# A change to a kernel

A Trainium2 kernel in raw Bass. Each change is traced through the code before it is run; then its result is given, and at the end why.

## The inputs

From the reference program:

~~~python
D_MODEL = 1024
BATCH = 1
SEQ = 512
DEPTH = 2
DEC_BATCH = 8
DEC_SEQ = 4
PAST_LEN = 4096
PAGE_SIZE = 128
MIX_WIDTH = D_MODEL
H_GLA = 4
DV_GLA = (MIX_WIDTH // 2) // H_GLA
DK_GLA = DV_GLA // 2
GATE_RANK = 16
GATE_TEMP = 16.0
H_RET = 4
DK_RET = (MIX_WIDTH // 2) // H_RET
DV_RET = DK_RET
D_FF = ((8 * D_MODEL // 3 + 127) // 128) * 128
CHUNK = 64
ROPE_BASE = 10000.0
EPS = 1e-6
PROJ_SIZES = (H_GLA * DK_GLA, H_GLA * DK_GLA, H_GLA * DV_GLA, H_GLA * DV_GLA, GATE_RANK,
              H_RET * DK_RET, H_RET * DK_RET, H_RET * DV_RET, H_RET * DV_RET)
PROJ_COLS = sum(PROJ_SIZES)
kernel_name = "hymba_gla_retnet_macaron_step"
_drawn_inputs = setup_inputs
def setup_inputs(seed: int = 0) -> dict:
    key = jax.random.key(seed)
    ks = jax.random.split(key, 16)
    f = jnp.float32
    nrm = lambda k, shape, s: jax.random.normal(k, shape, f) * s
    return {
        "x_prompt": nrm(ks[0], (BATCH, SEQ, D_MODEL), 1.0),
        "x_sample": nrm(ks[1], (DEC_BATCH, DEC_SEQ, D_MODEL), 1.0),
        "state_gla": nrm(ks[2], (DEPTH, DEC_BATCH, H_GLA, DK_GLA, DV_GLA), 2.0),
        "state_ret": nrm(ks[3], (DEPTH, DEC_BATCH, H_RET, DK_RET, DV_RET), 2.0),
        "norm_g": 1.0 + nrm(ks[4], (DEPTH, 6, D_MODEL), 0.05),
        "w1_gu": nrm(ks[5], (DEPTH, D_MODEL, 2 * D_FF), D_MODEL ** -0.5),
        "w1_down": nrm(ks[6], (DEPTH, D_FF, D_MODEL), D_FF ** -0.5),
        "w2_gu": nrm(ks[7], (DEPTH, D_MODEL, 2 * D_FF), D_MODEL ** -0.5),
        "w2_down": nrm(ks[8], (DEPTH, D_FF, D_MODEL), D_FF ** -0.5),
        "w_in": nrm(ks[9], (DEPTH, D_MODEL, PROJ_COLS), D_MODEL ** -0.5),
        "w_a2": nrm(ks[10], (DEPTH, GATE_RANK, H_GLA * DK_GLA), GATE_RANK ** -0.5),
        "b_a": nrm(ks[11], (DEPTH, H_GLA * DK_GLA), 0.1),
        "gn_gla": 1.0 + nrm(ks[12], (DEPTH, H_GLA * DV_GLA), 0.05),
        "gn_ret": 1.0 + nrm(ks[13], (DEPTH, H_RET * DV_RET), 0.05),
        "w_out": nrm(ks[14], (DEPTH, MIX_WIDTH, D_MODEL), MIX_WIDTH ** -0.5),
    }
def setup_inputs(seed=0):
    import zlib
    import numpy as np
    out = dict(_drawn_inputs(seed))
    spreads = {}
    factors = {}
    for name, (base, spread) in spreads.items():
        noise = np.random.default_rng([zlib.crc32(name.encode()), seed]).standard_normal(out[name].shape)
        drawn = base * np.exp(spread * noise) if base else spread * noise
        out[name] = __import__('jax').numpy.asarray(drawn.astype(out[name].dtype))
    for name, factor in factors.items():
        out[name] = (out[name] * factor).astype(out[name].dtype)
    return out
~~~

## The kernel

This version passes the check below. Parts that the changes do not touch are left out, as marked.

~~~python
from contextlib import ExitStack
import concourse.bass as bass
from concourse import mybir
F32 = mybir.dt.float32
F32R = mybir.dt.float32r
U8 = mybir.dt.uint8
ALU = mybir.AluOpType
ACT = mybir.ActivationFunctionType
AX = mybir.AxisListType
P = 128
EPS = 1e-6
LN_EXP = "natural_log_exp_and_others"
# ... lines 13 to 16 left out
CH = 128
LEVELS = (64, 32, 16, 8, 4, 2, 1)
PLAIN_GROUPS = 3
TERM_INPUTS = (4, 5, 6, 0, 1, 2, 3)
C_ORDER = ("c11", "u2", "u3", "u4_c22", "c12", "c21")
class Signal:
    def __init__(self, sem, per_layer):
        self.sem, self.per = sem, per_layer
    def at(self, l, i):
        return l * self.per + (i + 1)
def const_layout(HR, T, TS, NS):
    cols, at = {}, 0
    for name, n in (("ident", P), ("ones", P), ("eps", 1), ("k_decay", HR), ("k_decay_s", HR), ("decay_mask_s", HR * TS),
                    ("batch_mask", NS), ("cos", T), ("sin", T), ("decay_mask", HR * CH), ("q_decay", HR * CH),
                    ("scan_keep", T)):
        cols[name] = (at, at + n)
        at += n
    return cols, at
def trunk_kernel(nc, x_prompt, x_sample, state_gla, state_ret, norm_g, w1_gu, w1_down, w2_gu, w2_down,
                 w_in, w_a2, b_a, gn_gla, gn_ret, w_out, consts, masks,
                 y_prompt, y_sample, gla_p, ret_p, gla_s, ret_s, gammas):
    DEPTH, NS, HG, DKG, DV = state_gla.shape
    HR, DKR = state_ret.shape[2:4]
    TP, D = x_prompt.shape[1:]
    DS = x_sample.shape[1]
    TS = NS * DS
    T = TP + TS
    HALF = T // 2
    TA = 2 * CH
    TOK = (slice(0, TA), slice(TA, T))
    KD = D // P
# ... lines 48 to 53 left out
    QT = HG * DKG // P
    NN = norm_g.shape[1]
    DOWN_KT = [(KF + UNITS - 1 - u) // UNITS for u in range(UNITS)]
# ... lines 57 to 81 left out
    TILE0 = 2 * PLAIN_GROUPS
    NPAIR = KF - TILE0
    TH = T // 2
    KH = KD // 2
    NTERM = len(TERM_INPUTS)
    FIRST_HIGH = 4
    LATE = (NTERM - FIRST_HIGH) * KH
# ... lines 89 to 103 left out
    S = NCH
# ... lines 105 to 119 left out
    with ExitStack() as ctx:
        def sb(name, shape, dt=F32):
            return ctx.enter_context(nc.sbuf_tensor(name, shape, dt))
# ... lines 123 to 131 left out
            return out
        x = sb("x", [P, KD, T])
        raw = sb("raw", [P, UNITS, UNIT_KT, P])
        w_hi = sb("w_hi", [P, SPLIT_SLOTS, UNIT_KT // 2, P], F32R)
        w_lo = sb("w_lo", [P, SPLIT_SLOTS, UNIT_KT // 2, P], F32R)
        TAB0 = cc["cos"][0]
        cst = sb("cst", [P, TAB0])
        late_hi, late_lo = overlay(("late_hi", [P, 2, KH, P], F32R), ("late_lo", [P, 3, KH, P], F32R))
        tab = sb("tab", [P, consts.shape[1] - TAB0])
        msk = sb("msk", [P, masks.shape[1]], U8)
        rstd_pre = sb("rstd_pre", [P, T])
        acc = sb("acc", [P, T])
        low_away, = overlay(("low_away", [P, T], F32R))
        sq = sb("sq", [P, 2, T])
        tmp = sb("tmp", [P, 2, T])
        vecs = sb("vecs", [P, NV])
        chunk_decay = sb("chunk_decay", [P, QT, NCH + NS])
        last_hi, = overlay(("last_hi", [P, KH, P], F32R))
        s_gla = sb("s_gla", [P, 2, 2, QT, DV])
        a_raw = sb("a_raw", [P, KD, GR])
        a_w = sb("a_w", [P, KD, 2 * GR], F32R)
        xs_hi, xs_lo = overlay(("xs_hi", [P, KD, T], F32R), ("xs_lo", [P, KD, T], F32R))
        y, = overlay(("y", [P, KD, T], F32))
        _, held = overlay(("ahead_of_held", [P, KD * T], F32), ("held", [P, HELD, 2, P], F32R))
        ret_state, gla_state, v_gla_s, v_split, k_split = overlay(
            ("ret_state", [P, HR, NS, DV], F32), ("gla_state", [P, QT, NS, DV], F32),
            ("v_gla_s", [TS, HG, P], F32), ("v_split", [P, HA, P], F32R),
            ("k_split", [P, HR * P + QT * P], F32R))
        _, v_spread, k_spread = overlay(
# ... lines 161 to 166 stand in the diff
        _, xn = overlay(("ahead_of_xn", [P, (KF + 9) * T], F32), ("xn", [P, 4, KH, TH], F32))
        x_tok, vec_rows, mask_rows = overlay(("x_tok", [P, NCH + 1, D], F32), ("vec_rows", [P, P], F32),
                                             ("mask_rows", [P, masks.shape[1]], F32))
        y_tok, = overlay(("y_tok", [P, NCH + 1, D], F32))
        (qk_a, b_cum, e_buf, k_lvl, _, q_dec, k_dec, v_t, g_t, q_r, k_r, a_gla, a_gla_s, a_ret_s,
         w_a2_sb) = overlay(
            ("qk_a", [P, 2 * QT, T], F32), ("b_cum", [P, QT, T], F32), ("e_buf", [P, QT, T], F32),
            ("k_lvl", [P, QT, T], F32), ("spare", [P, QT, HALF], F32),
            ("q_dec", [P, QT, T], F32),
            ("k_dec", [P, QT, T], F32),
            ("v_t", [P, HA, T], F32),
            ("g_t", [P, HA, T], F32),
            ("q_r", [P, HR, T], F32), ("k_r", [P, HR, T], F32),
            ("a_gla", [P, 2, NCH, 2, CH], F32),
            ("a_gla_s", [TS, 2, 2, TS], F32), ("a_ret_s", [TS, HR, TS], F32),
            ("w_a2_sb", [2 * GR, QT * P], F32))
        v_tok, k_tok, a_ret, s_ret, o_tok, rms, v_ret_s = overlay(
            ("v_tok", [P, 2, HA, P], F32),
# ... lines 185 to 198 left out
        sb("h_place", [P, 2 * KF * T])
# ... lines 200 to 204 left out
        ps = ctx.enter_context(nc.psum_tensor("ps", [P, 8, 512], F32))
        ps_row = ps.rearrange("p b c -> p (b c)")
        def pair(i):
            at = 2 * i * 512 + 512 - TA
            return ps_row[:, at:at + T]
# ... lines 210 to 219 left out
        kept, u_2, u_3 = rstd_pre[:, 0:TH], acc[:, 0:TH], acc[:, TH:T]
# ... lines 221 to 251 left out
        gate_scaled, up_scaled = sig("gate_scaled", 2 * TILE0), sig("up_scaled", 2 * TILE0)
        gate_silu, h_prod = sig("gate_silu", 2 * TILE0), sig("h_prod", 2 * TILE0)
        xn_ready, t_ready = sig("xn_ready", 2 * KD), sig("t_ready", 2 * 4)
        xb_high, xb_ready = sig("xb_high", 2 * NTERM), sig("xb_ready", 2 * NTERM)
# ... lines 256 to 293 left out
        def wait(eng, signal, l, i):
            eng.wait_ge(signal.sem, signal.at(l, i))
# ... lines 296 to 314 left out
        def sum_place(n, i):
            return ps[:, SUM_BANK[min(n, 2)][i], :].rearrange("p (k m) -> p k m", k=KH)
# ... lines 317 to 322 left out
                wait(eng, outer_ready, l, f * len(POOL_LOWS) + POOL_LOWS.index((n, j)))
            else:
                wait(eng, inner_ready, l, f * len(DVE_LOWS) + DVE_LOWS.index((n, j)))
        def wait_sum(eng, l, f, n, i):
            wait(eng, sum_ready, l, (f * NPAIR + n) * 4 + SUM_ORDER[min(n, 2)].index(i))
        def wait_c(eng, l, f, n, which):
            wait(eng, c_ready, l, (f * NPAIR + n) * len(C_ORDER) + C_ORDER.index(which))
        def wait_slot(eng, l, f, n, j):
            if n:
                wait_done(eng, l, f, n - 1, j)
            elif j < SPLIT_SLOTS:
                eng.wait_ge(split_used[j], 2 * plain_end(l, f) + 1)
            elif (l, f) != (0, 0):
                wait_done(eng, l, f - 1, NPAIR - 1, j)
        def term_source(n, j):
            gate, up = 2 * (n % 2), 2 * (n % 2) + 1
            for i, term in SUM_TERM.items():
                if term == j:
                    return sum_place(n, i)
# ... lines 342 to 347 stand in the diff
            eng.wait_ge(sent_away, 16 * ((2 * l + f) * NAWAY + t - AWAY0 + 1))
        def wait_in_tile(eng, l, t):
            wait_unit(eng, l * GROUPS + (WIN + (t - 1) // UNITS), (t - 1) % UNITS)
        def y_buf(q):
            return y_out if q == 1 else y
        held_ends = [sum(DOWN_KT[:u + 1]) * 2 * P for u in HELD_UNITS]
        needs = [min(n for n, end in enumerate(held_ends) if end >= min((k + 1) * T, held_ends[-1])) for k in range(KD)]
        HELD_PLACE = {k: n for k, n in enumerate(needs) if k == 0 or n != needs[k - 1]}
        STATS_BEHIND = {(l, q): (l, q - 1) if q else (l - 1, 2) for l in range(DEPTH) for q in range(3) if l or q}
        def wait_x(eng, l, q, a, k):
            if l == 0 and q == 0:
                eng.wait_ge(x_ready.sem, a * (KP + 1) + k // 2 + 1)
            else:
                eng.wait_ge(x_ready.sem, X0 + (l * 3 + q - 1) * 2 * KP + a * KP + k // 2 + 1)
        THIRD_OWN, LAST_OWN = {2: w_third}, {2: w_third, 3: w_fourth}
        def weight_place(u, half, k0, n, keep, own=None):
            if own is not None:
                return own[:, k0:k0 + n, 0, :], own[:, k0:k0 + n, 1, :]
            if keep:
                at = sum(DOWN_KT[:u]) + k0
                return held[:, at:at + n, 0, :], held[:, at:at + n, 1, :]
# ... lines 369 to 379 left out
        def _(sp):
# ... lines 381 to 392 left out
            def load_next(l, f, n, e, w_gu, w_down):
# ... lines 394 to 396 left out
                elif e == 0:
# ... lines 398 to 401 left out
                if n < NPAIR:
                    col = (TILE0 + n) * P + e * FF
# ... lines 404 to 413 left out
            def fetch(l, f, part):
                wait_done(sp, l, f, NPAIR - 1, part)
                t0, t1 = AWAY0 + part * KH, min(AWAY0 + (part + 1) * KH, AWAY1)
# ... lines 417 to 419 left out
            def ffn(l, f, w_gu, w_down):
# ... lines 421 to 427 left out
                for n in range(NPAIR):
                    load_next(l, f, n + 2, 1, w_gu, w_down)
                    if AWAY0 <= TILE0 + n - 1 < AWAY1:
                        send_away(l, f, TILE0 + n - 1)
# ... lines 432 to 471 left out
        def _(pool):
# ... lines 473 to 475 left out
            def group(g, kts, order=UNIT_ORDER, keep=(), own={}):
                for i, (u, half) in enumerate(order):
# ... lines 478 to 480 left out
                    pool.tensor_tensor(lo, raw[:, u, k0:k0 + n, :], hi.bitcast(F32), ALU.subtract)\
# ... lines 482 to 488 left out
            def mask_queries(l):
# ... lines 490 to 496 left out
                for n, src, dst in ((QT, q_dec, q_gla_s), (HR, q_r, q_ret_s)):
                    for b0, nb in ((0, NS - 1), (NS - 1, 1)):
                        t0, at, step_ = TP + b0 * DS, b0 * (TS + DS), (TS + DS if nb > 1 else DS)
                        scale = q_decay if n == HR else ones[:, 0:n * DS].rearrange("p (h b t) -> p h b t", h=n, b=1)
                        o = pool.tensor_tensor(
                            dst[:, :, at:at + nb * step_].rearrange("p h (b t) -> p h b t", b=nb)[:, :, :, 0:DS],
# ... lines 503 to 505 left out
            def term_low(l, f, n, j):
                wait_high(pool, l, f, n, j)
                pool.tensor_tensor(term_lo[j], term_source(n, j), term_hi[j].bitcast(F32), ALU.subtract)\
                    .then_inc(outer_ready.sem, 1)
            for l in range(DEPTH):
                for f in range(2):
# ... lines 512 to 514 left out
                    for n, j in POOL_LOWS:
                        if j == 6 and n + 1 < NPAIR:
                            wait_sum(pool, l, f, n + 1, 1)
                        elif j == 6:
                            wait(pool, h_ready, l, f * KF + TILE0 + n - 1)
                        elif (n, j) == (1, 0):
                            wait(pool, h_ready, l, f * KF + TILE0 - 1)
# ... lines 522 to 525 left out
                    if f == 0:
                        wait(pool, a_high, l, 0)
                        pool.tensor_tensor(a_w[:, :, GR:2 * GR], a_raw[:, :, :], a_w[:, :, 0:GR].bitcast(F32),
                                           ALU.subtract).then_inc(a_split.sem, 1)
# ... lines 530 to 537 left out
        def _(pe):
# ... lines 539 to 567 left out
                mm.then_inc(pre_sum.sem, 1)
            def up_chunk(g, par):
                for j in range(2):
                    unit(g, 2 * par + j, KD, xs_hi, xs_lo, 0, 4 * par + 2 * j, True, True)
            def late_sums(n, j):
                return [(n, SUM_TERM[i]) for i, bank in SUM_BANK[min(n, 2)].items() if bank == j and SUM_TERM[i] > j]
            def pair_terms(l, f, n):
                i = f * NPAIR + n
                for j, c_ in enumerate(TERM_INPUTS):
                    wait_term(pe, l, f, n, j)
                    if n == 0:
                        wait(pe, xb_ready, l, f * NTERM + j)
                        if j in (0, 4):
                            wait(pe, up_scaled, l, f * TILE0 + TILE0 - 2 + j // 4)
                    elif j == 0:
                        wait(pe, kept_ready, l, i - 1)
                    else:
                        wait_c(pe, l, f, n - 1, ("c11", "u2", "u4_c22", "u3", "c12", "c21")[j - 1])
                    for m, t in late_sums(n, j):
# ... lines 587 to 593 stand in the diff
                for d in (2 * j, 2 * j + 1):
                    for c_ in range(2 * a, 2 * a + 2):
                        at = (d % 2 * 2 + c_ % 2) * P
                        mm = pe.transpose(ps[:, TURN_BANKS[a][j], at:at + P], x_tok[:, c_, d * P:(d + 1) * P], ident)
                mm.then_inc(x_turned, 1)
            def turn_others():
                pe.wait_ge(sample_loaded, 16)
                pe.wait_ge(vec_ready, 1)
                for d in range(KD):
                    mm = pe.transpose(ps[:, 1, d * TS:(d + 1) * TS], x_tok[0:TS, NCH, d * P:(d + 1) * P], ident[0:TS, 0:TS])
                mm.then_inc(x_turned, 1)
                for c_ in range(NCH // 2, NCH):
                    pe.wait_ge(x_loaded[c_], 16)
                pe.wait_ge(x_ready.sem, KP)
                for j in range(KP):
                    turn_inputs(j, 1)
            def first_three(l, q, g0):
                for a in range(2):
                    for half, k0, n in half_units(KD):
# ... lines 613 to 635 left out
            def ffn(l, f):
# ... lines 637 to 639 left out
                elif l == 0:
# ... lines 641 to 644 left out
                for i in range(1, PLAIN_GROUPS):
                    for par in range(2):
                        wait(pe, up_scaled, l, f * TILE0 + 2 * i + par - 2)
# ... lines 648 to 651 left out
                def wait_h(k):
                    if not AWAY0 <= k < AWAY1:
                        wait(pe, h_ready, l, f * KF + k)
                    elif (k - AWAY0) % KH == 0:
                        pe.wait_ge(fetched[(k - AWAY0) // KH], 16 * (2 * l + f + 1))
# ... lines 657 to 727 left out
            def level_scores(l, n):
# ... lines 729 to 734 left out
                for c_ in range(NCH):
                    for hh in range(QT):
                        at = (c_ * QT + hh) * (CH // 2)
                        for p in range(2):
                            rows = slice(p * DKG, (p + 1) * DKG)
                            mm = pe.matmul(ps[:, 4 + 2 * (n % 2) + p, at:at + CH // 2],
# ... lines 741 to 761 left out
            def turn(l, c_):
# ... lines 763 to 767 left out
                elif c_ == 1:
                    wait(pe, o_normed, l, 0)
                elif c_ == 2:
# ... lines 771 to 794 left out
            def scores(l, c_):
# ... lines 796 to 811 left out
                for h in range(HG):
                    q, p = h // 2, h % 2
                    at = (HR + q) * P + p * DKG
                    mm = pe.matmul(ps[p * DKG:(p + 1) * DKG, b0 + 3, (QT + q) * DV:(QT + q + 1) * DV],
                                   k_tok[:, at:at + DKG], v_tok[:, c_ % 2, h, :], start=True, stop=True)
# ... lines 817 to 899 left out
            def step(l, kind, c_):
                if kind == "turn":
                    turn(l, c_)
                elif kind == "scores":
# ... lines 904 to 1031 left out
        def _(act):
            def pre_high(l, q, a, k):
                wait_x(act, l, q, a, k)
                act.activation(xs_hi[:, k, TOK[a]], x[:, k, TOK[a]], ACT.Copy, scale=gain(l, 2 * q, k))\
# ... lines 1036 to 1045 left out
            def split_high(g, u, kts, halves_of=(0, 1), keep=False, own=None):
                for half in halves_of:
# ... lines 1048 to 1053 left out
                    act.activation(hi, raw[:, u, k0:k0 + n, :], ACT.Copy).then_inc(hi_split, 1)
# ... lines 1055 to 1061 left out
            def pre_norm(l, q, first=0):
# ... lines 1063 to 1073 left out
                    split_high(g, 2, FULL_KT, own=w_third)
                for k in range(KD):
                    pre_high(l, q, 1, k)
                    if k % 4 == 3:
                        pre_square(l, q, k // 2 - 1)
                        pre_square(l, q, k // 2)
                split_high(g, 3, FULL_KT)
                if q != 1:
                    split_high(g + 1, 0, FULL_KT)
                if q == 0:
                    act.dma_start(a_raw[:, :, :], w_in[l, :, A_LO:A_LO + GR].rearrange("(k p) m -> p k m", p=P))\
                        .then_inc(a_loaded, 16)
                elif q == 1:
                    for i in range(2):
                        act.dma_start(w_a2_sb[i * GR:(i + 1) * GR, :], w_a2[l]).then_inc(w_a2_loaded, 16)
                wait(act, pre_sum, l, q)
                for cols, place in STATS_PLACE:
                    o = act.activation(rstd_pre[:, cols], place, ACT.Ln, bias=eps, scale=1.0 / D)
                o.then_inc(pre_log.sem, 1)
# ... lines 1093 to 1102 stand in the diff
                    wait_pair(act, l, f, n, 2 * (n % 2))
                elif j == 6:
                    wait_pair(act, l, f, n, 2 * (n % 2) + 1)
                else:
                    wait_sum(act, l, f, n, 3 if j == 4 else 4)
                wait_slot(act, l, f, n, j)
                act.activation(term_hi[j], term_source(n, j), ACT.Copy).then_inc(term_high.sem, 1)
            def xb_split(l, f, c_):
                if c_ in (4, 5):
                    wait(act, xn_ready, l, f * KD + (KH - 1 if c_ == 4 else KD - 1))
# ... lines 1113 to 1121 stand in the diff
                    wait_c(act, l, f, n - 1, "u2")
                else:
                    wait(act, up_scaled, l, f * TILE0 + TILE0 - 1)
                act.activation(kept, ps[:, 0, 0:TH], ACT.Copy).then_inc(kept_ready.sem, 1)
            def silu_pair(l, f, n):
                wait_c(act, l, f, n, "c12")
                act.activation(tmp[:, 0, :], tmp[:, 0, :], ACT.Silu).then_inc(pair_silu.sem, 1)
            def pair_high(l, f, n):
                wait(act, h_made, l, f * NPAIR + n)
                act.activation(h_hi[:, TILE0 + n, :], tmp[:, 1, :], ACT.Copy).then_inc(hh_ready.sem, 1)
            def down_split(l, f, u, half):
                wait_done(act, l, f, NPAIR - 1, split_slot(u, half))
                split_high(l * GROUPS + DOWN[f], u, DOWN_KT, (half,))
            def pair_window(l, f, n):
                more = n + 1 < NPAIR
                if n:
                    term_split(l, f, n, 6)
# ... lines 1139 to 1145 stand in the diff
                    plain_tile(l, f, TILE0 - 1)
                    xb_split(l, f, 2)
                    plain_high(l, f, TILE0 - 1)
                    xb_split(l, f, 3)
                if more:
                    for j in range(6):
                        term_split(l, f, n + 1, j)
                else:
                    for u, half in UNIT_ORDER[0:4]:
                        down_split(l, f, u, half)
                silu_pair(l, f, n)
            def up(l, f):
                act.preload_act_table(ACT.Silu)
                g = l * GROUPS + UP[f]
# ... lines 1160 to 1173 stand in the diff
                    pair_window(l, f, n)
                pair_high(l, f, NPAIR - 1)
                for u in (2, 3):
                    split_high(l * GROUPS + DOWN[f], u, DOWN_KT)
            def first_units(l, q, units):
                if q == 2 and l == DEPTH - 1:
                    return
                g = first_group(l + q // 2, (q + 1) % 3)
                for u, half in units:
                    split_high(g, u, FULL_KT, (half,))
            def split_before(l, q, g0, m):
                if q != 1:
                    split_high(g0 + m + 1, 0, DOWN_KT, keep=(m + 2 == KD))
                    split_high(g0 + m + 1, 1, DOWN_KT, (0,), keep=(m + 2 == KD))
                elif m + 2 == KD - 1:
                    split_high(g0 + (m + 2) // UNITS, (m + 2) % UNITS, FULL_KT, (0,), own=w_fourth)
            def split_behind(l, q, g0, m):
                if q != 1:
                    split_high(g0 + m + 1, 1, DOWN_KT, (1,), keep=(m + 2 == KD))
                    split_high(g0 + m + 1, 2, DOWN_KT, keep=(m + 2 == KD))
                    split_high(g0 + m + 1, 3, DOWN_KT)
                elif m + 2 < KD - 1:
                    split_high(g0 + (m + 2) // UNITS, (m + 2) % UNITS, FULL_KT, own=w_third if m + 2 == KD - 2 else None)
                elif m + 2 < KD:
                    split_high(g0 + (m + 2) // UNITS, (m + 2) % UNITS, FULL_KT, (1,), own=w_fourth)
            def evict(l, q, m, cols=slice(0, T)):
# ... lines 1200 to 1203 left out
                act.activation(y_buf(q)[:, m, cols], tile, ACT.Copy, scale=post_gain(l, q, m))\
                    .then_inc(y_read.sem, 1)
            def post_norm(l, q, g0, last_unit, after_tile=None):
                if q != 1:
                    act.preload_act_table_set(LN_EXP)
                if q == 0:
                    act.wait_ge(a_loaded, l * 16 + 16)
                    act.activation(a_w[:, :, 0:GR], a_raw[:, :, :], ACT.Copy).then_inc(a_high.sem, 1)
# ... lines 1212 to 1251 left out
            def swap_halves(l, t):
# ... lines 1253 to 1257 left out
                act.activation(tmp[0:hd, 1, :], src[hd:2 * hd, :], ACT.Copy)
                act.activation(tmp[hd:2 * hd, 1, :], src[0:hd, :], ACT.Copy).then_inc(swapped.sem, 1)
            def act_step(l, kind, c_):
                n, b0 = 2 if c_ == S else HA, BANK0[c_]
                if kind == "turn":
# ... lines 1263 to 1267 left out
                    for i in range(2):
                        act.activation(v_tok[:, c_ % 2, 4 * i:4 * i + 4, :],
                                       ps[:, b0 + i, :].rearrange("p (h v) -> p h v", v=DV), ACT.Copy)
                    act.activation(k_tok[:, KR:KR + KG], ps[:, b0 + 3, 0:KG], ACT.Copy).then_inc(v_tok_ready.sem, 1)
                elif kind == "squares":
# ... lines 1273 to 1279 left out
                elif kind == "root":
# ... lines 1281 to 1288 left out
            def copy_first(l):
                wait(act, o_turned, l, 0)
                for a in range(2):
                    o = act.activation(v_t[:, 4 * a:4 * a + 4, 0:CH],
                                       ps[:, BACK_BANKS[0][a], :].rearrange("p (h t) -> p h t", t=CH), ACT.Copy)
                o.then_inc(first_copied.sem, 1)
            def take_sample(l, part):
                wait(act, turned, l, S + part)
                bank = ps[:, BANK0[S] + part, :].rearrange("p (h v) -> p h v", v=DV)
                act.activation((v_gla_s, v_ret_s)[part][:, :, :], bank[0:TS], ACT.Copy)
                act.activation(v_split[:, HG * part:HG * part + HG, :], bank, ACT.Copy).then_inc(v_high.sem, 1)
            def take_sample_keys(l):
                act.activation(k_split[:, KR:KR + KG], ps[:, BANK0[S] + 3, 0:KG], ACT.Copy)
                wait(act, k_decayed, l, 0)
                act.activation(k_split[:, 0:KR], tmp[:, 0, 0:KR], ACT.Copy).then_inc(k_high.sem, 1)
# ... lines 1304 to 1311 left out
            def high_outputs(l, part):
# ... lines 1313 to 1315 left out
                for h in range(HA):
                    act.activation(o_hi[:, h, CONV[part]], v_t[:, h, CONV[part]], ACT.Copy, scale=head_gain(l, h))\
# ... lines 1318 to 1321 left out
            def store_sample_state(l, i):
# ... lines 1323 to 1327 left out
                elif h % 2:
# ... lines 1329 to 1339 left out
            act.activation(vecs[:, :], ps[:, 0, 0:NV], ACT.Copy).then_inc(vec_ready, 1)
            act.wait_ge(vec_ready, 1)
            for l in range(DEPTH):
                for n in (1, 5):
                    g = vecs[:, (l * NN + n) * KD:(l * NN + n + 1) * KD]
                    act.activation(g, g, ACT.Copy, scale=0.5).then_inc(vec_ready, 1)
# ... lines 1346 to 1412 left out
            for n, (chunks, half) in enumerate(((range(0, 2), 0), (range(0, 2), 1), (range(2, 4), 0))):
                act.wait_ge(y_turned, n + 1)
                for c_ in chunks:
                    act.activation(y_tok[:, c_, half * W:(half + 1) * W], ps[:, 2 * c_ + half, :], ACT.Copy)\
                        .then_inc(y_copied, 1)
            act.wait_ge(y_turned, 5)
            act.activation(y_tok[0:TS, NCH, 0:W], ps[0:TS, 0, :], ACT.Copy).then_inc(y_copied, 1)
            act.wait_ge(states_stored, DEPTH * STATE_DMAS)
        @block.vector
        def _(dve):
            def pre_low(l, q, a, k):
                wait(dve, xh_ready, l, (2 * q + a) * KD + k)
                dve.scalar_tensor_tensor(out=xs_lo[:, k, TOK[a]], in0=x[:, k, TOK[a]], scalar=gain(l, 2 * q, k),
                                         in1=xs_hi[:, k, TOK[a]].bitcast(F32), op0=ALU.mult, op1=ALU.subtract)\
# ... lines 1427 to 1430 left out
                    if ready is not None:
                        wait(dve, xsq_ready, l, q * KP + ready)
                    if step is not None:
                        wait(dve, xsq_step, l, q * KP + step)
                    dve.tensor_tensor(x_sq[:, to:to + size, :], x_sq[:, to:to + size, :], x_sq[:, frm:frm + size, :], ALU.add)\
                       .then_inc(xsq_step.sem, 1)
            def plain_scale(l, f, t):
                u = 2 * (t % 2) + 1
                wait(dve, pre_ready, l, 2 * f)
                wait_unit(dve, l * GROUPS + UP[f] + t // 2, u)
                dve.tensor_tensor(tmp[:, 0, :], pair(u - 1), rstd_pre[:, :], ALU.mult).then_inc(gate_scaled.sem, 1)
                dve.tensor_tensor(tmp[:, 1, :], pair(u), rstd_pre[:, :], ALU.mult).then_inc(up_scaled.sem, 1)
            def plain_product(l, f, t):
                wait(dve, gate_silu, l, f * TILE0 + t)
                wait(dve, up_scaled, l, f * TILE0 + t)
                dve.tensor_tensor(tmp[:, 0, :], tmp[:, 0, :], tmp[:, 1, :], ALU.mult).then_inc(h_prod.sem, 1)
            def plain_low(l, f, t):
                wait(dve, hh_ready, l, f * KF + t)
# ... lines 1449 to 1456 stand in the diff
                                             in1=rstd_pre[:, :].rearrange("p (h t) -> p h t", h=2),
                                             op0=ALU.mult, op1=ALU.mult).then_inc(xn_ready.sem, 1)
# ... lines 1459 to 1465 stand in the diff
                    wait(dve, xn_ready, l, f * KD + KD - 1)
                    wait(dve, xb_ready, l, f * NTERM)
                    o = dve.tensor_tensor(xn[:, 0], xn[:, 1], xn[:, 0], ALU.subtract)
                elif i == 2:
                    wait(dve, t_ready, l, f * 4)
                    o = dve.tensor_tensor(t_2[:, :, :], xn[:, 3], xn[:, 0], ALU.subtract)
                elif i == 3:
                    o = dve.tensor_tensor(xn[:, 1], xn[:, 3], xn[:, 1], ALU.subtract)
                else:
                    wait(dve, t_ready, l, f * 4 + 1)
                    wait(dve, xb_ready, l, f * NTERM + 1)
                    o = dve.tensor_tensor(xn[:, 2], xn[:, 2], t_2[:, :, :], ALU.subtract)
                o.then_inc(t_ready.sem, 1)
            def wait_place_read(l, f, n, i):
                if n == 0 or (n, i) == (1, 1):
                    wait(dve, up_scaled, l, f * TILE0 + TILE0 - 2 + n)
                elif n == 1:
                    wait_c(dve, l, f, 0, {3: "u4_c22", 2: "u2", 4: "u3"}[i])
                elif i == 3:
                    wait_term(dve, l, f, n - 1, 4)
                elif i == 2:
# ... lines 1487 to 1489 left out
            def term_sum(l, f, n, i):
# ... lines 1491 to 1494 left out
                a11, a12, a21, a22 = raw[:, gate, 0:KH, :], raw[:, gate, KH:KD, :], raw[:, up_, 0:KH, :], raw[:, up_, KH:KD, :]
                if i == 1:
                    o = dve.tensor_tensor(sum_place(n, 1), a21, a22, ALU.add)
                elif i == 2:
                    wait_sum(dve, l, f, n, 1)
                    o = dve.tensor_tensor(sum_place(n, 2), sum_place(n, 1), a11, ALU.subtract)
                elif i == 3:
                    o = dve.tensor_tensor(sum_place(n, 3), a11, a21, ALU.subtract)
                else:
                    wait_sum(dve, l, f, n, 2)
                    o = dve.tensor_tensor(sum_place(n, 4), a12, sum_place(n, 2), ALU.subtract)
                o.then_inc(sum_ready.sem, 1)
            def term_low(l, f, n, j):
                wait_high(dve, l, f, n, j)
                dve.tensor_tensor(term_lo[j], term_source(n, j), term_hi[j].bitcast(F32), ALU.subtract)\
                   .then_inc(inner_ready.sem, 1)
            def take_c(l, f, n, which):
                wait_done(dve, l, f, n, {"c11": 1, "u2": 2, "u3": 4, "u4_c22": 3, "c12": 5, "c21": 6}[which])
                if which == "c11":
                    wait(dve, kept_ready, l, f * NPAIR + n)
                    o = dve.tensor_tensor(tmp[:, 0, 0:TH], ps[:, 1, 0:TH], kept, ALU.add)
                elif which == "u2":
                    o = dve.tensor_tensor(u_2, ps[:, 2, 0:TH], kept, ALU.add)
                elif which == "u3":
                    wait_c(dve, l, f, n, "u2")
                    o = dve.tensor_tensor(u_3, ps[:, 4, 0:TH], u_2, ALU.add)
                elif which == "u4_c22":
                    wait_c(dve, l, f, n, "u3")
                    o = dve.tensor_tensor(tmp[:, :, TH:T], ps[:, 3:4, 0:TH].broadcast_to([P, 2, TH]),
                                          acc[:, :].rearrange("p (u t) -> p u t", u=2), ALU.add)
                elif which == "c12":
                    wait_c(dve, l, f, n, "u4_c22")
                    o = dve.tensor_tensor(tmp[:, 0, TH:T], ps[:, 5, 0:TH], tmp[:, 0, TH:T], ALU.add)
                else:
                    o = dve.tensor_tensor(tmp[:, 1, 0:TH], ps[:, 6, 0:TH], u_3, ALU.add)
# ... lines 1530 to 1534 left out
            def pair_low(l, f, n):
                t = TILE0 + n
# ... lines 1537 to 1546 left out
                dve.tensor_tensor(place, tmp[:, 1, :], h_hi[:, t, :].bitcast(F32), ALU.subtract).then_inc(h_ready.sem, 1)
            def pair_window(l, f, n):
                more = n + 1 < NPAIR
                if n:
                    take_c(l, f, n - 1, "c21")
                    pair_product(l, f, n - 1)
                    if more:
                        term_sum(l, f, n + 1, 3)
                    pair_low(l, f, n - 1)
                    take_c(l, f, n, "c11")
                    if more:
                        term_sum(l, f, n + 1, 1)
                        term_sum(l, f, n + 1, 2)
                    take_c(l, f, n, "u2")
                    if more:
                        term_sum(l, f, n + 1, 4)
                        term_low(l, f, n + 1, 2)
                        term_low(l, f, n + 1, 3)
                    take_c(l, f, n, "u3")
                    take_c(l, f, n, "u4_c22")
                    if more:
                        term_low(l, f, n + 1, 4)
                    take_c(l, f, n, "c12")
                    if more:
# ... lines 1571 to 1577 stand in the diff
                    xb_low(l, f, 5)
                    term_sum(l, f, 1, 1)
                    xb_low(l, f, 6)
                    plain_low(l, f, TILE0 - 1)
                    take_c(l, f, n, "c11")
                    take_c(l, f, n, "u2")
                    term_sum(l, f, 1, 2)
                    take_c(l, f, n, "u3")
                    term_sum(l, f, 1, 4)
                    take_c(l, f, n, "u4_c22")
                    term_sum(l, f, 1, 3)
                    take_c(l, f, n, "c12")
# ... lines 1590 to 1604 stand in the diff
                    term_low(l, f, 0, j)
                for n in range(NPAIR):
                    pair_window(l, f, n)
                take_c(l, f, NPAIR - 1, "c21")
                pair_product(l, f, NPAIR - 1)
                pair_low(l, f, NPAIR - 1)
            def add_squares(l, q, m):
                if m == 0 or m == KD - 1:
                    return
                wait(dve, y_sq, l, Y_AT[q] + m)
                if m > 1:
                    wait(dve, acc_step, l, q * (KD - 2) + m - 2)
                cols = TOK[0] if q == 1 and m == KD - 2 else slice(0, T)
                dve.tensor_tensor(acc[:, cols], sq[:, 0, :] if m == 1 else acc[:, cols], sq[:, m % 2, cols], ALU.add)\
                   .then_inc(acc_step.sem, 1)
            def residual(l, q, pre=None):
                def wait_place(k):
                    if k in HELD_PLACE:
                        wait(dve, held_used, l, q // 2 * len(HELD_UNITS) + HELD_PLACE[k])
# ... lines 1624 to 1672 left out
            def exponents(l, s):
# ... lines 1674 to 1676 left out
                if s == "k":
                    for t0, w, m in ((0, TP, CH), (TP, TS, DS)):
                        b = b_cum[:, :, t0:t0 + w].rearrange("p q (n m) -> p q n m", m=m)
                        e = e_buf[:, :, t0:t0 + w].rearrange("p q (n m) -> p q n m", m=m)
                        o = dve.tensor_tensor(e, b[:, :, :, m - 1:m].broadcast_to([P, QT, w // m, m]), b, ALU.subtract)
# ... lines 1682 to 1687 left out
                dve.tensor_tensor(e[:, :, :, 0, :], ref, b[:, :, :, 0, :], ALU.subtract)
                dve.tensor_tensor(e[:, :, :, 1, :], b[:, :, :, 1, :], ref, ALU.subtract).then_inc(diff_ready.sem, 1)
            def products(l, s):
# ... lines 1691 to 1697 left out
                elif s == "k":
# ... lines 1699 to 1710 left out
            def take_scores(l, n):
# ... lines 1712 to 1715 left out
                for p in range(2):
# ... lines 1717 to 1732 left out
                    elif n == NL:
# ... lines 1734 to 1751 left out
            def low_values(l, part):
                wait(dve, v_high, l, part)
                low, heads = slice(P // 2, P), slice(HG * part, HG * part + HG)
                dve.tensor_tensor(v_split[low, heads, :], ps[low, BANK0[S] + part, :].rearrange("p (h v) -> p h v", v=DV),
                                  v_split[low, heads, :].bitcast(F32), ALU.subtract).then_inc(v_low.sem, 1)
            def low_keys(l):
                wait(dve, k_high, l, 0)
                for at in (TS, 3 * TS):
                    low = slice(at, at + TS)
                    dve.tensor_tensor(k_split[low, 0:KR], tmp[low, 0, 0:KR], k_split[low, 0:KR].bitcast(F32), ALU.subtract)
                    o = dve.tensor_tensor(k_split[low, KR:KR + KG], ps[low, BANK0[S] + 3, 0:KG],
                                          k_split[low, KR:KR + KG].bitcast(F32), ALU.subtract)
# ... lines 1764 to 1849 left out
            def low_outputs(l, part):
                for h in range(HA):
                    wait(dve, oh_ready, l, part * HA + h)
                    dve.scalar_tensor_tensor(out=o_lo[:, h, CONV[part]], in0=v_t[:, h, CONV[part]], scalar=head_gain(l, h),
                                             in1=o_hi[:, h, CONV[part]].bitcast(F32), op0=ALU.mult, op1=ALU.subtract)\
                       .then_inc(ol_ready.sem, 1)
            def mask_values(l, i):
# ... lines 1857 to 1859 left out
                elif i == 0:
# ... lines 1861 to 1880 left out
            def dve_step(l, kind, c_):
                if kind == "turn":
                    turn_keys(l, c_)
                elif kind == "scores":
                    decay_scores(l, c_)
                elif kind == "state":
                    update_states(l, c_)
                elif kind == "squares":
                    sum_squares(l, c_)
                elif kind == "root":
# ... lines 1891 to 1919 left out
            for l in range(DEPTH):
# ... lines 1921 to 1924 left out
                for t in IN_ORDER:
# ... lines 1926 to 1946 left out
                    if t == SCAN_SLOT:
# ... lines 1948 to 1950 left out
                        dve.tensor_tensor(k_lvl[:, :, :], k_lvl[:, :, :], e_buf[:, :, :], ALU.subtract)\
# ... lines 1952 to 2020 left out
def _tables(np, HR, DKR, TP, NS, DS):
    TS = NS * DS
# ... lines 2023 to 2042 left out
    j = np.arange(TS)
    put("k_decay_s", np.stack([g ** (DS - 1 - j % DS) for g in gam], 1))
    d = j[None, :] - j[:, None]
    same = j[None, :] // DS == j[:, None] // DS
    put("decay_mask_s", np.stack([np.where(same & (d >= 0), g ** np.maximum(d, 0), 0.0) for g in gam], 1))
    keep = np.ones((P, T))
    keep[:, 0:TP:CH] = 0.0
    keep[:, TP::DS] = 0.0
    put("scan_keep", keep)
    put("batch_mask", (j[:, None] // DS == np.arange(NS)[None, :]).astype(np.float32))
    put("eps", np.full((P, 1), EPS))
    parts = []
    t = np.arange(CH // 2)
    for m in LEVELS:
        parts.append((i[:, None] // (2 * m) == t[None, :] // m) & (i[:, None] % (2 * m) < m))
    parts.append(np.eye(CH, dtype=bool))
    return tab, np.concatenate(parts, 1).astype(np.float32), [float(g) for g in gam]
def kernel(**inputs):
    import numpy as _np
# ... lines 2062 to 2068 stand in the diff
    HR, DKR = given["state_ret"].shape[2:4]
    B, TP, D = given["x_prompt"].shape
    DS = given["x_sample"].shape[1]
    given["consts"], given["masks"], gammas = _tables(_np, HR, DKR, TP, NS, DS)
    for name, a in given.items():
        arrays[f"in_{name}_dram"] = a
        args.append(nc.dram_tensor(f"in_{name}_dram", a.shape, _mybir.dt.from_np(a.dtype), kind="ExternalInput").ap())
    outs = [(B, TP, D), (NS, DS, D), (DEPTH, B, HG, DKG, DV), (DEPTH, B, HR, DKR, DV),
            (DEPTH, NS, HG, DKG, DV), (DEPTH, NS, HR, DKR, DV)]
    for i, shape in enumerate(outs):
        args.append(nc.dram_tensor(f"out_{i}_dram", shape, F32, kind="ExternalOutput").ap())
    trunk_kernel(nc, *args, gammas)
    r = _run(nc, [arrays], core_ids=[0])
    return tuple(r.results[0][f"out_{i}_dram"] for i in range(len(outs)))
~~~

## The check

Each version is built for the chip and then run in the instruction-level simulator with its race detector on. The run must end, and the outputs must be finite and agree with the reference within bounds. A version can fail by a data race, a semaphore race, a deadlock, NaN or inf, wrong values, a read of memory that it has not written, or a refusal by the build. The simulator fills memory that was never written with NaN and refuses most reads of bytes that still belong to an earlier tile.

## Change 1, to the kernel above

~~~diff
--- before.py
+++ after.py
@@ -161,6 +161,7 @@
             ("ahead_of_spread", [P, (HR + QT) * NS * DV + HG * P], F32), ("v_spread", [P, HA, P], F32),
             ("k_spread", [P, HR + QT, P], F32))
         xb, = overlay(("xb", [P, NTERM, 2, KH, TH], F32R))
+        xb_own = sb("xb_own", [P, 2, KH, TH], F32R)
         sb("xs_place", [P, 2 * KD * T])
         h_lo, h_hi = overlay(("h_lo", [P, KF, T], F32R), ("h_hi", [P, KF, T], F32R))
         _, t_2 = overlay(("ahead_of_t_2", [P, (LATE + TILE0) * T], F32), ("t_2", [P, KH, TH], F32))
@@ -342,6 +343,8 @@
             return {0: raw[:, gate, 0:KH, :], 1: raw[:, gate, KH:KD, :], 6: raw[:, up, KH:KD, :]}[j]
         def low_place(t):
             return h_lo[:, (t + LATE) % KF, :]
+        def xb_part(c_, part):
+            return xb_own[:, part] if c_ == 0 else xb[:, c_, part]
         def xb_source(c_):
             return t_2[:, :, :] if c_ == 6 else xn[:, {0: 0, 1: 1, 2: 3, 3: 2, 4: 0, 5: 2}[c_], :, :]
         def wait_away(eng, l, f, t):
@@ -587,7 +590,7 @@
                         wait_term(pe, l, f, m, t)
                     for k in range(KH):
                         for m, (w, part) in enumerate(((term_hi, 0), (term_hi, 1), (term_lo, 0))):
-                            mm = pe.matmul(ps[:, j, 0:TH], w[j][:, k, :], xb[:, c_, part, k, :],
+                            mm = pe.matmul(ps[:, j, 0:TH], w[j][:, k, :], xb_part(c_, part)[:, k, :],
                                            start=(k == 0 and m == 0), stop=(k == KH - 1 and m == 2))
                     mm.then_inc(term_done.sem, 1)
             def turn_inputs(j, a):
@@ -1093,10 +1096,10 @@
                 wait(act, pre_log, l, q)
                 act.activation(rstd_pre[:, :], rstd_pre[:, :], ACT.Exp, scale=-0.5).then_inc(pre_ready.sem, 1)
             def plain_tile(l, f, t):
-                wait(act, gate_scaled, l, f * TILE0 + t)
+                act.wait_ge(gate_scaled.sem, gate_scaled.at(l, f * TILE0 + t))
                 act.activation(tmp[:, 0, :], tmp[:, 0, :], ACT.Silu).then_inc(gate_silu.sem, 1)
             def plain_high(l, f, t):
-                wait(act, h_prod, l, f * TILE0 + t)
+                act.wait_ge(h_prod.sem, h_prod.at(l, f * TILE0 + t))
                 act.activation(h_hi[:, t, :], tmp[:, 0, :], ACT.Copy).then_inc(hh_ready.sem, 1)
             def term_split(l, f, n, j):
                 if j in (0, 1):
@@ -1113,9 +1116,9 @@
                 else:
                     if c_ != 2:
                         wait(act, t_ready, l, f * 4 + {6: 2, 0: 1, 1: 3, 3: 4}[c_] - 1)
-                    if c_ != 6:
+                    if c_ not in (0, 6):
                         act.wait_ge(split_used[SPLIT_SLOTS - 1], 2 * plain_end(l, f) + 1)
-                act.activation(xb[:, c_, 0], xb_source(c_), ACT.Copy).then_inc(xb_high.sem, 1)
+                act.activation(xb_part(c_, 0), xb_source(c_), ACT.Copy).then_inc(xb_high.sem, 1)
             def keep(l, f, n):
                 wait_done(act, l, f, n, 0)
                 if n:
@@ -1139,7 +1142,6 @@
                     pair_high(l, f, n - 1)
                     keep(l, f, n)
                 else:
-                    xb_split(l, f, 0)
                     term_split(l, f, 0, 3)
                     keep(l, f, n)
                     xb_split(l, f, 1)
@@ -1160,14 +1162,15 @@
                 for t in range(TILE0 - 1):
                     plain_tile(l, f, t)
                     plain_high(l, f, t)
-                    if t == 2:
-                        xb_split(l, f, 4)
-                        xb_split(l, f, 5)
-                    elif t == 3:
-                        xb_split(l, f, 6)
                     if t < TILE0 - 2:
                         for u in ((1,) if t == 0 else (2 * (t % 2), 2 * (t % 2) + 1)):
                             split_high(g + t // 2 + 1, u, FULL_KT)
+                    if t == 1:
+                        xb_split(l, f, 4)
+                        xb_split(l, f, 5)
+                    elif t == 2:
+                        xb_split(l, f, 6)
+                        xb_split(l, f, 0)
                 for j in (4, 6, 0, 1, 5, 2):
                     term_split(l, f, 0, j)
                 for n in range(NPAIR):
@@ -1449,8 +1452,8 @@
                 dve.tensor_tensor(low_place(t), tmp[:, 0, :], h_hi[:, t, :].bitcast(F32), ALU.subtract)\
                    .then_inc(h_ready.sem, 1)
                 wait(dve, h_ready, l, f * KF + t)
-            def norm_inputs(l, f):
-                for k in range(KD):
+            def norm_inputs(l, f, *ks):
+                for k in ks:
                     half = slice(2 * (k // KH), 2 * (k // KH) + 2)
                     dve.scalar_tensor_tensor(out=xn[:, half, k % KH, :], in0=x[:, k, :].rearrange("p (h t) -> p h t", h=2),
                                              scalar=gain(l, 4 * f, k),
@@ -1459,7 +1462,7 @@
             def xb_low(l, f, i):
                 c_ = TERM_INPUTS[i]
                 wait(dve, xb_high, l, f * NTERM + i)
-                dve.tensor_tensor(xb[:, c_, 1], xb_source(c_), xb[:, c_, 0].bitcast(F32), ALU.subtract)\
+                dve.tensor_tensor(xb_part(c_, 1), xb_source(c_), xb_part(c_, 0).bitcast(F32), ALU.subtract)\
                    .then_inc(xb_ready.sem, 1)
             def input_sum(l, f, i):
                 if i == 1:
@@ -1571,7 +1574,6 @@
                         term_low(l, f, n + 1, 5)
                 else:
                     plain_scale(l, f, TILE0 - 1)
-                    xb_low(l, f, 3)
                     term_low(l, f, 0, 3)
                     xb_low(l, f, 4)
                     plain_product(l, f, TILE0 - 1)
@@ -1590,15 +1592,34 @@
                     for j in (2, 3, 4, 5):
                         term_low(l, f, 1, j)
             def up(l, f):
-                behind = {1: lambda: norm_inputs(l, f),
-                          2: lambda: (xb_low(l, f, 0), xb_low(l, f, 1), input_sum(l, f, 1), input_sum(l, f, 2)),
-                          3: lambda: (xb_low(l, f, 2), input_sum(l, f, 3), input_sum(l, f, 4))}
-                for t in range(TILE0 - 1):
-                    plain_scale(l, f, t)
-                    plain_product(l, f, t)
-                    plain_low(l, f, t)
-                    if t in behind:
-                        behind[t]()
+                plain_scale(l, f, 0)
+                norm_inputs(l, f, 0)
+                plain_product(l, f, 0)
+                norm_inputs(l, f, 1)
+                plain_low(l, f, 0)
+                plain_scale(l, f, 1)
+                norm_inputs(l, f, 2)
+                plain_product(l, f, 1)
+                norm_inputs(l, f, 3)
+                plain_low(l, f, 1)
+                norm_inputs(l, f, 4, 5, 6, 7)
+                plain_scale(l, f, 2)
+                xb_low(l, f, 0)
+                plain_product(l, f, 2)
+                xb_low(l, f, 1)
+                plain_low(l, f, 2)
+                input_sum(l, f, 1)
+                input_sum(l, f, 2)
+                plain_scale(l, f, 3)
+                xb_low(l, f, 2)
+                plain_product(l, f, 3)
+                xb_low(l, f, 3)
+                plain_low(l, f, 3)
+                input_sum(l, f, 3)
+                input_sum(l, f, 4)
+                plain_scale(l, f, 4)
+                plain_product(l, f, 4)
+                plain_low(l, f, 4)
                 for i in SUM_ORDER[0]:
                     term_sum(l, f, 0, i)
                 for j in (4, 6, 5, 2):
@@ -2062,7 +2083,7 @@
     import concourse.bacc as _bacc
     from concourse import mybir as _mybir
     from concourse.bass_utils import run_bass_kernel_spmd as _run
-    nc = _bacc.Bacc("TRN2", target_bir_lowering=False, num_devices=1)
+    nc = _bacc.Bacc("TRN2", target_bir_lowering=False, num_devices=1, dynamic_dma_scratch_size=1024)
     arrays, args = {}, []
     given = {name: _np.ascontiguousarray(inputs[name]) for name in _INS}
     DEPTH, NS, HG, DKG, DV = given["state_gla"].shape
~~~

### Trace

**Step 1. The hunks in order.**
- A new SBUF tensor `xb_own`, `[P, 2, KH, TH]`, declared between the `xb` overlay and `sb("xs_place", ...)`.
- `xb_part(c_, part)` sends term input 0 to `xb_own` and the others to `xb`.
- The PE `pair_terms` matmul reads its moving operand through `xb_part`.
- `plain_tile` and `plain_high` write the same waits out as `wait_ge`.
- `xb_split`: input 0 no longer waits on `split_used[SPLIT_SLOTS - 1]`, and the destination goes through `xb_part`.
- ACT `pair_window`: `xb_split(l, f, 0)` is removed. ACT `up`: inputs 4 and 5 move to t = 1, inputs 6 and 0 to t = 2, all after the weight splits.
- DVE: `norm_inputs` takes a list of k, `xb_low` uses `xb_part`, `xb_low(3)` leaves the window, and `up` is unrolled.
- Bacc gets `dynamic_dma_scratch_size=1024`.

**Step 2. Sizes.** T = 512 + 32 = 544, TH = 272, KD = 8, KH = 4, NTERM = 7. `xb_own` takes 2·4·272·4 = 8704 bytes per partition. The Trainium skill's SBUF page gives a 16 KiB descriptor scratch. If the new argument shrinks that to 1024 bytes, 15360 bytes come free, more than 8704. The printed DMAs on ACT are hardware-generated ones, which do not use that ring. Space gives no finding.

**Step 3. Rewritten waits.** `wait(eng, signal, l, i)` is `eng.wait_ge(signal.sem, signal.at(l, i))`. The replacements have the same semaphore and value. No change.

**Step 4. Order of the xb_high increments.** `TERM_INPUTS = (4, 5, 6, 0, 1, 2, 3)`. ACT now issues 4, 5 (t = 1), 6, 0 (t = 2), then 1, 2, 3 in the window. DVE's `xb_low(i)` runs i = 0, 1, 2, 3 in `up` and 4, 5, 6 later. Counts and meanings still match.

**Step 5. Can ACT and DVE block each other?** ACT at t = 1 needs xn_ready up to KD - 1. DVE issues `norm_inputs(4..7)` after `plain_low(1)`, which needs `plain_high(1)`, already before it on ACT. `xb_low(0)` precedes `plain_product(2)` and `xb_low(1)` precedes `plain_low(2)`, and ACT makes xb_high 0 and 1 before `plain_tile(2)`. At t = 2 ACT waits for t_ready 2 and 1, made by `input_sum(2)` and `input_sum(1)` after `plain_low(2)`, which needs only `plain_high(2)`. `plain_scale(2)` needs tile 2's units 0 and 1, and unit 1 is split at t = 0. `xb_low(3)` needs the split of input 0 at t = 2, before `plain_tile(3)`. No cycle.

**Step 6. The xn reuse.** `input_sum(1)` overwrites `xn[:, 0]` behind `wait(dve, xb_ready, l, f * NTERM)`, so input 4 has been fully read. Input 0 then reads the new `xn[:, 0]` behind t_ready 1. `input_sum(4)` overwrites `xn[:, 2]` behind xb_ready 1. `input_sum(3)` writes `xn[:, 1]`, which neither 4, 5, 6 nor 0 reads. These hold.

**Step 7. Where does xb_own lie?** The body of `overlay` is left out, but its uses show the scheme: views are placed at the current address, which the next `sb` then really takes. `xs_hi, xs_lo`, `y`, `held`, `ret_state` and `xb` are all overlays, closed by `sb("xs_place", [P, 2 * KD * T])`, exactly the size of xs_hi plus xs_lo, 34816 bytes. `h_lo, h_hi` is likewise closed by `sb("h_place", [P, 2 * KF * T])`. Names such as "ahead_of_held" are padding from that shared start.

Call the start B. Then `xs_hi` is B to B+17408 and `xs_lo` is B+17408 to B+34816. `xb` has parts of 8704 bytes: input 0 is B to B+8704, input 3 ends at B+34816, and inputs 4 to 6 lie beyond both xs tensors. That agrees with the old wait set: 0 to 3 wait for the last plain matmul and 4 to 6 do not.

The new `sb("xb_own", ...)` is the first real allocation after the overlays, ahead of `xs_place`. It therefore takes B to B+8704: the same bytes as `xb[:, 0]`, and as `xs_hi[:, 0:4, :]` (4·544·4 = 8704). `xs_place` starts only afterwards. The buffer is not separate at all.

**Step 8. Is anything still reading those bytes?** The plain tiles 0 to 5 read `xs_hi` at every k, as `unit(..., xs_hi, xs_lo, ...)` in `up_chunk` shows. The dropped wait, `split_used[SPLIT_SLOTS - 1]` at `2 * plain_end(l, f) + 1`, held input 0 until those were done.

ACT's stream at t = 2 is: `plain_tile(2)`, `plain_high(2)`, `split_high(g + 2, 0)` and `split_high(g + 2, 1)` for tile 4, `xb_split(6)`, `xb_split(0)`. The last waits only for t_ready, reached after tile 2's product and DVE sums. Those imply PE finished tile 2, not tiles 3 and 4. Tile 4's splits may imply release of raw or split slots by older units, but nothing can imply completion of tile 4's own matmuls, whose weights were split just before.

PE reads `xs_hi[:, 0:4]` for tile 4 after up_scaled 2 and its hi and lo splits. No signal orders those reads with the ACT write of `xb_own[:, 0]`, in either direction.

**Step 9. And tile 5?** Its units 2 and 3 are split at t = 3, after `xb_split(0)` on the same ACT queue. PE's reads for tile 5 then come after the overwrite, so gate and up of tile 5 use term-input data as activations. This would be wrong values even without the race. `xb_own[:, 0]` covers `xs_hi` k = 0, 1; `xb_low(3)` on DVE writes `xb_own[:, 1]`, over k = 2, 3, before `plain_low(3)`, also with no wait on PE.

**Step 10. The shifted h region.** `h_lo` now starts at B+43520 while `xb` ends at B+60928, 8 tiles into h_lo instead of 12. `low_place` starts at tile LATE = 12, so this remains clear.

**Step 11. Weighing.** Queues, counts and sums hold. The fault is the place of `xb_own`: it aliases the first half of `xs_hi`, while input 0 lost the wait protecting those bytes. The first meeting should be an unordered ACT or DVE write against PE reads of tile 4, which a race detector should report before the bad values of tile 5 reach an output. The remaining doubt is the unprinted body of `overlay`. The forecast is a data race.

Verdict before the run: it fails with a data race (chance of passing: 8 in 100).

### Result

The version failed with a data race.

~~~text
RaceCondition: Single-core race (core 0)
WRITE(xb_own) without proper synchronization with prior op READ(xs_hi) which is PE instruction #440, but this WRITE is only synchronized with PE instructions through #435.
Prior Instruction I-2922 :  PE Matmult out=[dt.float32@ps_set+256:[[4096, 128], [1, 256]]] in=[dt.float32r@xs_hi_set:[[4352, 128], [1, 256]], dt.float32r@w_lo_set:[[2048, 128], [1, 128]]] start_tensor_calc=False stop_tensor_calc=False tile_size=(128, 128) tile_position=(0, 0) 
Current Instruction I-20128 : ACT Activation wait:S[t_ready]>=1 out=[dt.float32r@xb_own_set:[[2176, 128], [1, 1088]]] in=[dt.float32@xn_set:[[4352, 128], [1, 1088]], 0, 1, 0] func=ActivationFunctionType.Copy  update:S[xb_high]++1
~~~

## Trying a fix

Steps 7 and 8 found it: ACT's I-20128 writes `xb_own[:, 0]`, 1088 elements, over `xs_hi` while PE #440 (I-2922) may still read it; ACT is ordered only through #435. Step 9's tile 5 and `xb_low(3)` share the cure: declare `xb_own` before `xs_hi`. After `xs_place` it would cover `xb[:, 4]`.

~~~diff
--- before.py
+++ after.py
@@ -151,4 +151,5 @@
         a_raw = sb("a_raw", [P, KD, GR])
         a_w = sb("a_w", [P, KD, 2 * GR], F32R)
+        xb_own = sb("xb_own", [P, 2, KH, TH], F32R)
         xs_hi, xs_lo = overlay(("xs_hi", [P, KD, T], F32R), ("xs_lo", [P, KD, T], F32R))
         y, = overlay(("y", [P, KD, T], F32))
@@ -162,5 +163,4 @@
             ("k_spread", [P, HR + QT, P], F32))
         xb, = overlay(("xb", [P, NTERM, 2, KH, TH], F32R))
-        xb_own = sb("xb_own", [P, 2, KH, TH], F32R)
         sb("xs_place", [P, 2 * KD * T])
         h_lo, h_hi = overlay(("h_lo", [P, KF, T], F32R), ("h_hi", [P, KF, T], F32R))
~~~

`xb_own` gets 8704 bytes before every view that starts with `xs_hi`, so neither of its halves covers live activations. `xs_place` again starts where `xb` does, which restores the 12-tile offset that `LATE` needs in `h_lo`. The space total stays that of the version which built. The remaining risk is a second fault hidden by the early stop, such as the earlier `norm_inputs` writing `xn` over a buffer of the phase before. Its waits in `plain_scale` make a pass likely. Chance of passing: 85 in 100.

The patched version passed the check.

The run confirms that the overlap is gone and that the earlier `norm_inputs` brought no second fault under this check; the patched version was not run on a chip. The patch cures the fault: `xb_own` gets bytes of its own, with no wait added and the early split of input 0 kept. By the same reading of `overlay`, whose body is left out, the declaration could also stand just before `a_raw`; that was not run. Both hunks are one move, so neither was tested alone.

## Why change 1 failed

The deciding rule comes from the message: a write must be synchronized with prior reads of its bytes. The Trainium skill's architecture overview calls unsynchronized concurrent access to the same memory a real hazard. Before the change, the `split_used[SPLIT_SLOTS - 1]` wait protected these bytes; with `xb_own` apart from `xs_hi`, input 0 no longer needs it. On a chip, tile 5's matmuls would read term data, since its weights are split after the overwrite (not run).

The trace in hindsight. Step 7 decided it, by placing `xb_own` on `xs_hi`; step 8 then found no wait covering tile 4.

Step 10 was wrong to call the h region clear. `low_place` takes its index modulo KF = 22, so from t = 10 it returns to `h_lo` tiles 0 to 11. With `h_lo` at B+43520, tiles 0 to 3 were the bytes of `xb[:, 5]`, which term 1 reads, while `fetch` part 0 waits, of the last pair's terms, only for term 0. That this copy writes those tiles is inferred, since its lines and the value of `AWAY0` are left out, and no run reached it. The patch puts tiles 0 to 3 back on `xb[:, 4]`, which term 0 reads.

Step 7 inferred the left-out body of `overlay`; the message settles that both share bytes. Tile 4 in step 8 fits the printed output offset, but the message names no tile. Step 9's second fault, tile 5 reading overwritten activations, was not reached by a run; the patched version lacks it, because `xb_own` no longer shares bytes with `xs_hi`. The space doubt of step 2 is settled as well, since the patched version, with the same tensors, built and passed.

To carry over. When a buffer is added to free a write from a wait, work out its address against views that reserve nothing themselves: a real allocation made between the views and their placeholder lands on them. Then list the readers that the dropped wait covered.
